# A change to a kernel

A Trainium2 kernel in raw Bass. Each change is traced through the code before it is run; then its result is given, and at the end why.

## The inputs

From the reference program:

~~~python
D_MODEL = 1024
BATCH = 1
SEQ = 256
DEPTH = 2
HEAD_DIM = 64
BRANCH_WIDTH = 256
N_HEADS_A = 4
IDX_HEADS = 4
IDX_DIM = 32
TOPK_MAX = 256
N_GROUPS_B = 4
GROUP_DIM_B = 64
CHUNK = 128
N_HEADS_C = 4
CONV_WIDTH = 3
Q_BLOCK = 128
ROPE_THETA = 10000.0
N_BRANCH = 4
N_EXPERT_GROUPS = 4
EXPERTS_PER_GROUP = 8
N_EXPERTS = N_EXPERT_GROUPS * EXPERTS_PER_GROUP
TOPK_IN_GROUP = 2
D_EXPERT = 256
MOE_BLOCK = 128
EPS = 1e-6
SPLIT_SIZES = (BRANCH_WIDTH, BRANCH_WIDTH, BRANCH_WIDTH,
               IDX_HEADS * IDX_DIM, IDX_DIM, IDX_HEADS,
               BRANCH_WIDTH, BRANCH_WIDTH,
               BRANCH_WIDTH, BRANCH_WIDTH, BRANCH_WIDTH,
               BRANCH_WIDTH, BRANCH_WIDTH, BRANCH_WIDTH,
               N_BRANCH * D_MODEL)
W_IN_COLS = sum(SPLIT_SIZES)
kernel_name = 'hybrid_gated_mixer_hmoe'
_drawn_inputs = setup_inputs
def setup_inputs(seed: int = 0) -> dict:
    key = jax.random.key(seed)
    ks = jax.random.split(key, 19)
    def nrm(k, shape, fan):
        return jax.random.normal(k, shape, jnp.float32) * fan ** -0.5
    def noise(k, shape, s):
        return jax.random.normal(k, shape, jnp.float32) * s
    return {
        'x': jax.random.normal(ks[0], (BATCH, SEQ, D_MODEL), jnp.float32),
        'positions': jnp.broadcast_to(jnp.arange(SEQ, dtype=jnp.int32), (BATCH, SEQ)),
        'norm1_g': 1.0 + noise(ks[1], (DEPTH, D_MODEL), 0.02),
        'w_in': nrm(ks[2], (DEPTH, D_MODEL, W_IN_COLS), D_MODEL),
        'sgu_ln_g': 1.0 + noise(ks[3], (DEPTH, BRANCH_WIDTH), 0.02),
        'sgu_ln_b': noise(ks[4], (DEPTH, BRANCH_WIDTH), 0.02),
        'w_spatial': nrm(ks[5], (DEPTH, N_GROUPS_B, CHUNK, CHUNK), CHUNK),
        'b_spatial': 1.0 + noise(ks[6], (DEPTH, N_GROUPS_B, CHUNK), 0.1),
        'conv_w': nrm(ks[7], (DEPTH, CONV_WIDTH, BRANCH_WIDTH), CONV_WIDTH),
        'w_branch': nrm(ks[8], (DEPTH, N_BRANCH, BRANCH_WIDTH, D_MODEL), BRANCH_WIDTH),
        'w_out': nrm(ks[9], (DEPTH, D_MODEL, D_MODEL), D_MODEL),
        'norm2_g': 1.0 + noise(ks[10], (DEPTH, D_MODEL), 0.02),
        'w_router_group': nrm(ks[11], (DEPTH, D_MODEL, N_EXPERT_GROUPS), D_MODEL),
        'b_router_group': noise(ks[12], (DEPTH, N_EXPERT_GROUPS), 0.01),
        'w_router_expert': nrm(ks[13], (DEPTH, D_MODEL, N_EXPERTS), D_MODEL),
        'b_router_expert': noise(ks[14], (DEPTH, N_EXPERTS), 0.01),
        'w_exp_gate': nrm(ks[15], (DEPTH, N_EXPERTS, D_MODEL, D_EXPERT), D_MODEL),
        'w_exp_up': nrm(ks[16], (DEPTH, N_EXPERTS, D_MODEL, D_EXPERT), D_MODEL),
        'w_exp_down': nrm(ks[17], (DEPTH, N_EXPERTS, D_EXPERT, D_MODEL), D_EXPERT),
        'norm_f_g': 1.0 + noise(ks[18], (D_MODEL,), 0.02),
    }
def setup_inputs(seed=0):
    import zlib
    import numpy as np
    out = dict(_drawn_inputs(seed))
    spreads = {}
    factors = {'sgu_ln_g': 3.628, 'sgu_ln_b': 3.573, 'b_router_group': 4.051, 'norm_f_g': 2.908}
    for name, (base, spread) in spreads.items():
        noise = np.random.default_rng([zlib.crc32(name.encode()), seed]).standard_normal(out[name].shape)
        drawn = base * np.exp(spread * noise) if base else spread * noise
        out[name] = __import__('jax').numpy.asarray(drawn.astype(out[name].dtype))
    for name, factor in factors.items():
        out[name] = (out[name] * factor).astype(out[name].dtype)
    return out
~~~

## The kernel

This version passes the check below. Parts that the changes do not touch are left out, as marked.

~~~python
import math
from contextlib import ExitStack
import numpy as np
import concourse.bass as bass
from concourse import mybir
F32 = mybir.dt.float32
F32R = mybir.dt.float32r
I32 = mybir.dt.int32
ACT = mybir.ActivationFunctionType
ALU = mybir.AluOpType
AX = mybir.AxisListType
D = 1024
# ... lines 13 to 19 left out
NH = 4
# ... lines 21 to 79 left out
PER_LAYER = dict(
    hi_done=2 * NU, lo_done=2 * NU, half_used=2 * NU, xn_act=1, xn_dve=1, tr_out=3, diag_ok=1, ir_mm=1, xT_mm=13, xT_hi=10, xT_lo=12,
    first=1, ws_T=1, ws_ready=1, block_out=22, rot_i=2, rot_a=2, idx_T=1, idx_out=1, rel_mm=2, rel_out=2,
    qk_T=1, qk_out=1, zc_mm=2, zc_out=2, zabs=4, zln=2, zarg=2, zexp=2, pT_mm=4, pT_out=4, pv_mm=4, y_out=4,
    conv_y=1, ln_var=1, ln_root=1, vn_dve=1, vn_done=1, sgu_mm=1, yb_done=1, yT_mm=3, yT_hi_out=4, yT_lo_out=4,
    la_mm=2, la_max=2, la_exp=2, gate_prod=8, gate_sum=6, mid_mm=1, wide_mm=4, x_mid=2,
# ... lines 86 to 90 left out
def build(nc, x_in, positions, norm1_g, w_in, sgu_ln_g, sgu_ln_b, w_spatial, b_spatial, conv_w, w_branch,
          w_out, norm2_g, w_rg, b_rg, w_re, b_re, w_eg, w_eu, w_ed, norm_f_g, out):
    ctx = ExitStack()
    with ctx:
# ... lines 95 to 118 left out
        y_ab, y_c = yy[:, 0], yy[:, 1]
# ... lines 120 to 139 left out
        eps_t = sb("eps_t", [P, 1])
# ... lines 141 to 143 left out
        ir_bc = y_ab[:, 0, 0:T]
# ... lines 145 to 150 left out
        qkT_a = att(0).rearrange("p (m t) -> p m t", m=4)
        zc = att(1).rearrange("p (h s) -> p h s", h=NH)
# ... lines 153 to 184 left out
        ps = ctx.enter_context(nc.psum_tensor("ps", [P, 8, 512], F32))
# ... lines 186 to 212 left out
        zexp, pT_mm, pT_out, pv_mm, y_out = (
            sem("zexp"), sem("pT_mm"), sem("pT_out"), sem("pv_mm"), sem("y_out"))
        conv_y, ln_var, ln_root, vn_dve, vn_done = (
            sem("conv_y"), sem("ln_var"), sem("ln_root"), sem("vn_dve"), sem("vn_done"))
        sgu_mm, yb_done, yT_mm, yT_hi_out, yT_lo_out = (
            sem("sgu_mm"), sem("yb_done"), sem("yT_mm"), sem("yT_hi_out"), sem("yT_lo_out"))
        la_mm, la_max, la_exp, gate_prod, gate_sum = (
            sem("la_mm"), sem("la_max"), sem("la_exp"), sem("gate_prod"), sem("gate_sum"))
# ... lines 221 to 265 left out
        def load_mixer_unit(sp, u, l):
            kind = MIXER_UNITS[u]
            s = stage(u, l)
            if kind[0] == "in":
                _, c0, n, h = kind
                dst = slot(s).rearrange("p (k n) -> p k n", k=4)[:, :, 0:n]
                src = w_in_v[l][:, 4 * h:4 * h + 4, c0:c0 + n]
            elif kind[0] == "branch":
                dst = slot(s).rearrange("p (k n) -> p k n", k=2)
                src = w_br_v[l][kind[1]]
            else:
                dst = slot(s).rearrange("p (k n) -> p k n", k=2)
                src = w_out_v[l][:, 2 * kind[1]:2 * kind[1] + 2, :]
            sp.dma_start(dst, src).then_inc(st_loaded[s], 16)
# ... lines 280 to 308 left out
        def hid_bank(e):
            return 1 if e >= NE - 2 else 4
        def down_bank(e):
            return 5 * (1 - e % 2) if e >= LASTG else 5 + e % 2
        def load_unit_halves(sp, u, l):
            _, c0, n, h = MIXER_UNITS[u]
            s = stage(u, l)
            for j, loaded in enumerate((half_loaded, st_loaded[s])):
                sp.dma_start(slot(s).rearrange("p (k n) -> p k n", k=4)[:, 2 * j:2 * j + 2, 0:n],
                             w_in_v[l][:, 4 * h + 2 * j:4 * h + 2 * j + 2, c0:c0 + n]).then_inc(loaded, 16)
        def load_gate_or_up(sp, part, e, l):
            w = pair_slot(e, l)[:, part * UNIT:(part + 1) * UNIT]
            sp.dma_start(w.rearrange("p (c f) -> p c f", c=C), (w_eg_v, w_eu_v)[part][l * NE + e])\
                .then_inc(gu_loaded[e % RP], 16)
        def load_gate_up(sp, e, l):
            for part in range(2):
                load_gate_or_up(sp, part, e, l)
        def load_last_down(sp, l):
            halves = (last_half, d_loads(NE - 1, l)[0])
            for k in range(2):
                sp.dma_start(down_slot(NE - 1, l)[:, D * k:D * k + D], w_ed_v[l * NE + NE - 1][:, k, :])\
                    .then_inc(halves[k], 16)
        def load_down(sp, e, l):
            sp.dma_start(down_slot(e, l).rearrange("p (k d) -> p k d", k=2),
                         w_ed_v[l * NE + e]).then_inc(d_loads(e, l)[0], 16)
        x_pair, x_down = ring[:, MRING * UNIT:(MRING + 2) * UNIT], ring[:, (MRING + 2) * UNIT:]
        inv_freq = (ROPE_THETA ** (-np.arange(0, HD, 2) / HD)).astype(np.float32)
        SMALL_LOADS = 3 + 3 * DEPTH
        trig = tmpP[:, :, :].rearrange("p a n -> p (a n)")
        ang, red, freq, turn = trig[:, 0:64], trig[:, 64:128], trig[:, 128:160], trig[:, 160:224]
        gain = ring[:, 0:D]
        xg = ring[:, UNIT:2 * UNIT].rearrange("p (t d) -> p t d", t=TT)
        posf = scal[:, 0:TT]
        ss, var, sd, ir, nt = (scal[:, 2 * i:2 * i + 2] for i in range(1, 6))
        top8 = scal[:, 16:24]
        lmax, lneg, lsum, linv = (scal[:, 24 + 4 * i:28 + 4 * i] for i in range(4))
        lmv = scal[:, 40:44].rearrange("p (t k) -> p t k", t=TT)
        lvar, lsd, lrs = scal[:, 44:46], scal[:, 46:48], scal[:, 48:50]
        spare, t2, irs = scal[:, 58:59], scal[:, 60:62], scal[:, 62:64]
        def square_of_x(t):
# ... lines 349 to 354 stand in the diff
            act.wait_ge(squares, 2 * q + 2)
            nc.scalar.activation(sd, ss, ACT.Sqrt, bias=eps_t[:], scale=1.0 / D).then_inc(root, 1)
        def newton(link, r, s_, mhalf_v):
            link(nc.vector.reciprocal(r, s_))
            link(nc.vector.tensor_tensor(t2, r, r, ALU.mult))
            link(nc.vector.tensor_tensor(t2, t2, mhalf_v, ALU.mult))
            return nc.vector.scalar_tensor_tensor(r, t2, 1.5, r, ALU.add, ALU.mult)
        def inverse_rms(dve, link, q):
            dve.wait_ge(squares, 2 * q + 2)
            link(nc.vector.tensor_scalar(var, ss, 1.0 / D, EPS, ALU.mult, ALU.add))
            link(nc.vector.tensor_scalar(nt, var, -0.5, None, ALU.mult))
            dve.wait_ge(root, q + 1)
            newton(link, ir, sd, nt).then_inc(inv_rms, 1)
        def g1_col(l, c):
            return gT[:, C * l + c:C * l + c + 1]
        def g2_col(l, c):
            return gT[:, C * (DEPTH + l) + c:C * (DEPTH + l) + c + 1]
        def keep_warm(k, bank_no):
            for _ in range(k):
                nc.tensor.matmul(ps[:, bank_no, 0:P], ones[:], ident[:], start=True, stop=True,
                                 skip_group_check=True)
        xp = [x[:, t, :].rearrange("p (q c) -> p c q", c=C) for t in range(TT)]
        xnp = [wide[:, t, :].rearrange("p (c q) -> p c q", c=C) for t in range(TT)]
        def bank(b, n=1):
            return ps[:, b, :] if n == 1 else ps[:, b:b + n, :]
        with nc.Block() as whole:
            @whole.tensor
            def _(pe):
                pe.wait_ge(pool_c, 2)
                keep_warm(6, 3)
                extra = pe.alloc_register("pe_extra_passes")
                passes = []
                pe.reg_mov(extra, 0)
                pe.sem_inc(x_dn, 1)
                for l in range(DEPTH):
                    L = layer_count(l)
                    mm = nc.tensor.matmul
                    def transposes(dsts, srcs, done, idn=None):
                        for k, (d_, s_) in enumerate(zip(dsts, srcs)):
                            ins = nc.tensor.transpose(d_, s_, ident[:] if idn is None else idn)
                        ins.then_inc(done, 1)
                    def three(dst, st, mv, start, stop):
                        mm(dst, st[0], mv[0], start=start, stop=False, skip_group_check=True)
                        mm(dst, st[0], mv[1], start=False, stop=False, skip_group_check=True)
                        return mm(dst, st[1], mv[0], start=False, stop=stop, skip_group_check=True)
                    def h_tile(c, t=None):
                        cols = slice(0, T) if t is None else slice(P * t, P * t + P)
                        return hT_hi[:, c, cols], hT_lo[:, c, cols]
                    def w_tile(v, k, c0, n):
                        return (half_view(split_hi[:, v % SPLITS, :], v)[:, k, c0:c0 + n],
                                half_view(split_lo[:, v % SPLITS, :], v)[:, k, c0:c0 + n])
                    def emptied(k):
                        pe.wait_ge(*L(block_out, k + 1))
                        if k in (2, 3, 4):
                            pe.wait_ge(*L(tr_out, k - 1))
                    def in_half(v, use, layout="natural", between=None):
                        b0 = 2 * (use % 2)
                        h = MIXER_UNITS[v // 2][3]
                        n = unit_cols(v // 2)
                        pe.wait_ge(*L(lo_done, v + 1))
                        chunks = [(4 * h + 2 * (v % 2) + k, k) for k in range(2)]
                        begin, end = chunks[0][0] == 0, chunks[-1][0] == C - 1
                        if begin and use >= 2:
                            emptied(use - 2)
                        outs = []
                        if layout == "natural":
                            for t in range(TT):
                                outs.append((ps[:, b0 + t, 0:n], lambda c, k, t=t: h_tile(c, t),
                                             lambda c, k: w_tile(v, k, 0, n), True))
                        elif layout == "transposed":
                            for m in range(4):
                                outs.append((ps[:, b0 + m // 2, T * (m % 2):T * (m % 2) + T],
                                             lambda c, k, m=m: w_tile(v, k, P * m, P),
                                             lambda c, k: h_tile(c), m % 2 == 0))
                        else:
                            for t in range(TT):
                                outs.append((ps[:, b0, BW * t:BW * t + BW], lambda c, k, t=t: h_tile(c, t),
                                             lambda c, k: w_tile(v, k, 0, BW), t == 0))
                            for m in range(2):
                                outs.append((ps[:, b0 + 1, T * m:T * m + T],
                                             lambda c, k, m=m: w_tile(v, k, BW + P * m, P),
                                             lambda c, k: h_tile(c), m == 0))
                        if v < 4:
                            for c, k in chunks:
                                pe.wait_ge(*L(xT_lo, XT_GROUP_OF[c] + 1))
                                for dst, st, mv, opens in outs:
                                    ins = three(dst, st(c, k), mv(c, k), begin and k == 0 and opens,
                                                end and k == 1)
# ... lines 443 to 449 stand in the diff
                        ins.then_inc(half_used, 1)
                    def in_unit(u, use, layout="natural"):
                        in_half(2 * u, use, layout)
                        in_half(2 * u + 1, use, layout)
                    def wide_unit(u, use, st, first_, last_):
                        for v in (2 * u, 2 * u + 1):
                            pe.wait_ge(*L(lo_done, v + 1))
                            final_half = v == 2 * NU - 1
                            order = [(hf, t) for hf in range(2) for t in range(TT)]
                            if final_half:
                                order.sort(key=lambda o: o[1])
                            for n, (hf, t) in enumerate(order):
                                if first_ and v % 2 == 0 and t == 0:
                                    emptied(use + hf - 2)
                                ins = three(ps[:, 2 * hf + t, :], st(v % 2, t), w_tile(v, 0, 512 * hf, 512),
                                            first_ and v % 2 == 0, last_ and v % 2 == 1)
                                if final_half and n == 1:
                                    ins.then_inc(mid_mm, 1)
                                elif first_ and last_ and v % 2 == 1 and n == 1:
                                    ins.then_inc(wide_mm, 1)
                            ins.then_inc(half_used, 1)
                    def xT_at(c):
                        at = T * ((c - 1) % 2) if c else 0
                        return ps[:, XT_BANK[XT_GROUP_OF[c]], at:at + T]
                    def x_transposes(t, c0, c1):
                        for c in range(c0, c1):
                            ins = nc.tensor.transpose(xT_at(c)[:, P * t:P * t + P], x[:, t, P * c:P * c + P], ident[:])
                            if t == TT - 1 and c == XT_GROUPS[XT_GROUP_OF[c]][-1]:
                                ins.then_inc(xT_mm, 1)
                    def logits(qk, t, b0, done):
                        w = P * (t + 1)
                        for m in range(2):
                            for r in range(2):
                                ins = mm(ps[:, b0 + r, 256 * m:256 * m + w],
                                         qk[HD * r:HD * r + HD, m, P * t:P * t + P],
                                         qk[HD * r:HD * r + HD, 2 + m, 0:w], start=(m == 0), stop=True,
                                         skip_group_check=True)
                        ins.then_inc(done, 1)
                    def p_transposes(src, t, b0):
                        for b in range(t + 1):
                            for h in range(NH):
                                ins = nc.tensor.transpose(ps[:, b0 + b, P * h:P * h + P],
                                                          src[:, h, P * b:P * b + P], ident[:])
                        ins.then_inc(pT_mm, 1)
                    def pv(v, t, b0):
                        for s_, h in enumerate((0, 2, 1, 3)):
# ... lines 496 to 500 left out
                    def y_transposes(y, b0):
                        transposes([ps[:, b0, T * k + P * t:T * k + P * t + P]
                                    for k in range(2) for t in range(TT)],
                                   [y[:, t, P * k:P * k + P] for k in range(2) for t in range(TT)], yT_mm)
                    def y_tile(ring_at):
                        return lambda k, t: (yT_hi[:, ring_at, k, P * t:P * t + P],
                                             yT_lo[:, ring_at, k, P * t:P * t + P])
# ... lines 508 to 524 left out
                    if l == 0:
                        in_unit(0, 0)
                    else:
                        in_half(0, 0, "natural", lambda: x_quarter(2))
                        x_quarter(3)
                        in_half(1, 0)
                    in_unit(1, 0)
                    in_unit(2, 1)
                    in_unit(3, 1)
# ... lines 534 to 544 left out
                    in_unit(4, 2, "transposed")
                    in_unit(5, 2, "transposed")
                    pe.wait_ge(*L(idx_out, 1))
                    pe.wait_ge(*L(ws_ready, 1))
                    for t, b0 in ((0, 4), (1, 6)):
                        w = P * (t + 1)
                        for h in range(IH):
                            dst = ps[:, 4, P * h:P * h + P] if t == 0 else ps[:, 6 + h // 2,
                                                                             T * (h % 2):T * (h % 2) + T]
                            ins = mm(dst, iqT[:, h, P * t:P * t + P], ikT[:, 0:w], start=True, stop=True,
                                     skip_group_check=True)
                        ins.then_inc(rel_mm, 1)
                    pe.wait_ge(*L(rot_a, 2))
                    pe.wait_ge(*L(rel_out, 1))
                    for m in range(4):
                        for t in range(TT):
                            ins = nc.tensor.transpose(ps[:, 4 + m // 2, T * (m % 2) + P * t:T * (m % 2) + P * t + P],
                                                      qkr[:, t, P * m:P * m + P], ident[:])
                    ins.then_inc(qk_T, 1)
                    in_unit(6, 3, "mixed")
                    in_unit(7, 3, "mixed")
                    pe.wait_ge(*L(rel_out, 2))
                    emptied(2)
                    logits(qkT_c, 0, 6, zc_mm)
                    in_unit(8, 4, "transposed")
                    in_unit(9, 4, "transposed")
                    pe.wait_ge(*L(qk_out, 1))
                    logits(qkT_c, 1, 4, zc_mm)
                    in_unit(10, 5)
                    in_unit(11, 5)
                    pe.wait_ge(*L(yT_lo_out, 1))
                    wide_unit(12, 6, y_tile(0), True, True)
                    in_unit(13, 8)
                    pe.wait_ge(*L(zexp, 1))
                    pe.wait_ge(*L(zc_out, 1))
                    p_transposes(zc, 0, 6)
                    in_unit(14, 8)
                    pe.wait_ge(*L(pT_out, 1))
                    pv(vc, 0, 7)
                    in_unit(15, 9)
                    pe.wait_ge(*L(vn_done, 1))
                    for g in range(NG):
# ... lines 587 to 607 stand in the diff
                    in_unit(20, 13)
                    pe.wait_ge(*L(la_exp, 1))
                    p_transposes(sc, 0, 6)
                    in_unit(21, 13)
                    pe.wait_ge(*L(pT_out, 3))
                    pv(vi, 0, 7)
                    pe.wait_ge(*L(la_exp, 2))
                    p_transposes(zc, 1, 4)
                    wide_unit(22, 14, y_tile(0), True, True)
                    in_unit(23, 16)
                    pe.wait_ge(*L(pT_out, 4))
                    pe.wait_ge(*L(y_out, 3))
                    pv(vi, 1, 7)
                    in_unit(24, 16)
                    pe.wait_ge(*L(y_out, 4))
                    y_transposes(y_ab, 6)
                    in_unit(25, 17)
                    in_unit(26, 17)
                    pe.wait_ge(*L(yT_lo_out, 4))
                    wide_unit(27, 18, y_tile(1), True, True)
# ... lines 628 to 634 stand in the diff
                                        for k in range(2) for t in range(TT)],
# ... lines 636 to 641 stand in the diff
                    def m_tile(u):
                        if u < 2:
                            return lambda k, t: (yT_hi[:, u, k, P * t:P * t + P], yT_lo[:, u, k, P * t:P * t + P])
                        return lambda k, t: (hT_hi[:, 2 * u + k, P * t:P * t + P],
                                             hT_hi[:, 2 * u + k - 4, P * t:P * t + P])
                    wide_unit(32, 22, m_tile(0), True, False)
                    pe.wait_ge(*L(gate_sum, 6))
                    m_transposes(4)
                    wide_unit(33, 22, m_tile(1), False, False)
                    pe.wait_ge(*L(xT_lo, 9))
                    wide_unit(34, 22, m_tile(2), False, False)
                    wide_unit(35, 22, m_tile(3), False, True)
                    pe.wait_ge(router_loaded, 16 * 2 * (l + 1))
                    keep_warm(4, 7)
                    for t in range(TT):
                        pe.wait_ge(*L(x_mid, t + 1))
                        for c in range(C):
                            ins = nc.tensor.transpose(ps[:, 4 + 2 * t + c // 4, P * (c % 4):P * (c % 4) + P],
                                                      x[:, t, P * c:P * c + P], ident[:])
                            if c % 4 == 3:
                                ins.then_inc(xT_mm, 1)
                    for t in range(TT):
                        for c in range(C):
                            if c % 4 == 0:
                                pe.wait_ge(*(L(xT_lo, 10), L(xT_lo, 11), L(xT_lo, 12), L(xT_hi, 10))[2 * t + c // 4])
                            ins = mm(ps[:, t, 0:NG + NE], hT[:, c, P * t:P * t + P], wr[:, c, :],
                                     start=(c == 0), stop=(c == C - 1), skip_group_check=True)
                        ins.then_inc(route_mm, 1)
                    keep_warm(11, 7)
                    pe.wait_ge(*L(member_ok, 1))
                    m0, m1 = member[:, 0:1, :], member[:, 1:2, :]
                    mm(ps[:, 2, 0:64], incl_T[:], member[:], start=True, stop=False, skip_group_check=True)
                    mm(ps[:, 2, 32:96], ones[:], m0.broadcast_to([P, 2, NE]), start=False, stop=False,
                       skip_group_check=True)
                    mm(ps[:, 2, 64:96], ones[:], m1, start=False, stop=True, skip_group_check=True)\
                        .then_inc(rank_mm, 1)
                    keep_warm(5, 7)
                    def gather(g, dst_done):
                        for b in range(2):
                            for c in range(4):
# ... lines 682 to 686 left out
                            if dst_done is gath_mm or b == 1:
                                ins.then_inc(dst_done, 1)
                    def gate_up(w, hg, i, b, done, second_half=None):
                        w = w.rearrange("p (s c f) -> p s c f", s=2, c=C)
                        for c in range(C):
                            if c == C // 2 and second_half is not None:
# ... lines 693 to 702 left out
                    def down(w, par, b, done, second_half=None):
                        w = w.rearrange("p (k d) -> p k d", k=2)
                        for k in range(2):
                            if k == 1 and second_half is not None:
# ... lines 707 to 861 left out
            def _(sp):
# ... lines 863 to 869 left out
                for l in range(DEPTH):
# ... lines 871 to 923 left out
                    def extra_pass(g):
                        n = sp.snap(extra)
                        for i in range(GE):
                            sp.wait_ge(x_dn, 4 * n + i + 1)
                            for part, src in enumerate((w_eg_v, w_eu_v)):
# ... lines 929 to 951 left out
            def _(act):
                act.dma_start(pos_i[:], positions[0].rearrange("(t p) -> p t", p=P),
                              allow_slow_non_contiguous=True).then_inc(pos_loaded, 16)
                for k, src in enumerate((norm1_g, norm2_g)):
# ... lines 956 to 963 left out
                for l in range(DEPTH):
# ... lines 965 to 970 left out
                    def block_evac(k, dst, b0, func=ACT.Copy, n=512):
# ... lines 972 to 975 left out
                        A(dst, ps[:, b0:b0 + 2, 0:n], func).then_inc(block_out, 1)
# ... lines 977 to 984 left out
                    def token_evac(k, dst, b0, func=ACT.Copy, n=512):
                        act.wait_ge(*L(half_used, 2 * LAST_UNIT[k] + 2))
                        for t in range(TT):
                            ins = A(dst[:, t, :], ps[:, b0 + t, 0:n], func, scale=ir[:, t:t + 1])
# ... lines 989 to 997 left out
                    def yT_high(k, at, b0):
                        act.wait_ge(*L(yT_mm, k))
                        A(yT_hi[:, at, :, :], ps[:, b0, :], ACT.Copy).then_inc(yT_hi_out, 1)
# ... lines 1001 to 1004 left out
                    def softplus(t):
                        w = P * (t + 1)
                        z, s_ = zc[:, :, 0:w], sc[:, :, 0:w]
# ... lines 1008 to 1013 left out
                    def stick_exp(t):
                        w = P * (t + 1)
                        act.wait_ge(*L(zarg, t + 1))
                        A(zc[:, :, 0:w], zc[:, :, 0:w], ACT.Exp).then_inc(zexp, 1)
# ... lines 1018 to 1054 left out
                    act.wait_ge(*L(first, 1))
                    for h in range(IH):
                        A(iqT[ID * h:ID * h + ID, h, :], ps[ID * h:ID * h + ID, 5, 0:T], ACT.Copy)
                    A(ikT, ps[:, 5, T:2 * T], ACT.Copy).then_inc(idx_out, 1)
                    hi(6)
                    act.wait_ge(*L(half_used, 2 * LAST_UNIT[2] + 2))
                    A(qkT_c[:, 0:2, :], bank(0), ACT.Copy).then_inc(block_out, 1)
                    act.wait_ge(*L(rel_mm, 1))
                    A(zc[:, 0:2, :], ps[:, 4, :], ACT.Relu).then_inc(rel_out, 1)
                    act.wait_ge(*L(rel_mm, 2))
                    A(sc[:, :, :], ps[:, 6:8, :], ACT.Relu).then_inc(rel_out, 1)
                    hi(7)
                    act.wait_ge(*L(qk_T, 1))
                    A(qkT_a, ps[:, 4:6, :], ACT.Copy).then_inc(qk_out, 1)
                    hi(8)
                    act.wait_ge(*L(half_used, 2 * LAST_UNIT[3] + 2))
                    for t in range(TT):
                        ins = A(vc[:, t, :], ps[:, 2, BW * t:BW * t + BW], ACT.Copy, scale=ir[:, t:t + 1])
                    ins.then_inc(block_out, 1)
                    hi(9)
                    hi_half(20, l)
                    softplus(0)
                    hi_half(21, l)
                    act.wait_ge(*L(half_used, 2 * LAST_UNIT[4] + 2))
                    A(cxT[:, 0:2, :], bank(0), ACT.Copy).then_inc(block_out, 1)
                    hi(11)
                    preload_gelu()
                    act.wait_ge(*L(conv_y, 1))
                    A(yT_hi[:, 0, :, :], cxT[:, 2:4, :], ACT.Copy).then_inc(yT_hi_out, 1)
                    hi(12)
                    token_evac(5, uv, 2, ACT.Gelu_apprx_tanh)
                    hi(13)
                    block_evac(6, br[:, 0, :, :], 0)
                    block_evac(7, br[:, 1, :, :], 2)
                    hi(14)
                    stick_exp(0)
                    act.wait_ge(*L(ln_var, 1))
                    A(lsd, lvar, ACT.Sqrt).then_inc(ln_root, 1)
                    hi(15)
                    p_evac(1, 0, 6)
                    softplus(1)
# ... lines 1096 to 1104 stand in the diff
                    hi(18)
                    act.wait_ge(*L(gate_prod, 2))
                    block_evac(10, br[:, 0, :, :], 0)
                    yT_high(2, 0, 5)
                    block_evac(11, br[:, 1, :, :], 2)
                    hi(19)
                    hi(20)
                    softmax_exp(0, sc)
                    token_evac(12, sig, 0, ACT.Sigmoid)
                    hi(21)
                    softmax_exp(1, zc)
                    hi(22)
                    p_evac(3, 0, 6)
                    act.wait_ge(*L(gate_sum, 1))
                    token_evac(13, sig, 2, ACT.Sigmoid)
                    hi(23)
                    act.wait_ge(*L(pv_mm, 3))
                    p_evac(4, 1, 4)
                    act.wait_ge(*L(gate_prod, 4))
                    block_evac(14, br[:, 0, :, :], 0)
                    block_evac(15, br[:, 1, :, :], 2)
                    hi(24)
                    hi(25)
                    act.wait_ge(*L(gate_sum, 2))
                    token_evac(16, sig, 0, ACT.Sigmoid)
                    hi(26)
                    yT_high(3, 1, 6)
                    hi(27)
                    act.wait_ge(*L(gate_sum, 3))
                    token_evac(17, sig, 2, ACT.Sigmoid)
                    hi(28)
                    act.wait_ge(*L(gate_prod, 6))
                    block_evac(18, br[:, 0, :, :], 0)
                    block_evac(19, br[:, 1, :, :], 2)
                    hi(29)
                    hi(30)
                    act.wait_ge(*L(gate_sum, 4))
                    token_evac(20, sig, 0, ACT.Sigmoid)
                    hi(31)
                    def mT_high(k, dst, b0):
                        for b in range(2):
                            act.wait_ge(*L(xT_mm, k + b + 2))
                            A(dst(b), ps[:, b0 + b, :], ACT.Copy).then_inc(xT_hi, 1)
                    mT_high(4, lambda b: yT_hi[:, b, :, :], 4)
                    hi(32)
                    act.wait_ge(*L(gate_sum, 5))
                    token_evac(21, sig, 2, ACT.Sigmoid)
# ... lines 1152 to 1238 left out
            def _(pool):
# ... lines 1240 to 1243 left out
                nc.gpsimd.memset(eps_t[:], EPS)
# ... lines 1245 to 1270 left out
                def layer_load(layer):
                    for k, src in enumerate((sgu_ln_g, sgu_ln_b)):
# ... lines 1273 to 1287 left out
                for l in range(DEPTH):
# ... lines 1289 to 1356 left out
                    for j in range(2, 7):
# ... lines 1358 to 1360 left out
                        nc.gpsimd.tensor_tensor(m, m, sig[:], ALU.add).then_inc(gate_sum, 1)
# ... lines 1362 to 1403 left out
            def _(dve):
# ... lines 1405 to 1446 left out
                for l in range(DEPTH):
# ... lines 1448 to 1465 left out
                    def scaled_evac(k, dst, src):
                        dve.wait_ge(*L(half_used, 2 * LAST_UNIT[k] + 2))
                        V.tensor_tensor(dst, src.rearrange("p (m t) -> p m t", m=2),
                                        ir_bc.rearrange("p (o t) -> p o t", o=1).broadcast_to([P, 2, T]),
                                        ALU.mult).then_inc(tr_out, 1)
                    def yT_low(k, at, b0):
                        dve.wait_ge(*L(yT_hi_out, k))
                        V.tensor_tensor(yT_lo[:, at, :, :].rearrange("p k t -> p (k t)"), ps[:, b0, :],
                                        yT_hi[:, at, :, :].rearrange("p k t -> p (k t)").bitcast(F32),
                                        ALU.subtract).then_inc(yT_lo_out, 1)
                    def index_score(t):
# ... lines 1477 to 1479 left out
                        for h in range(IH):
                            rel = zc[:, 0:2, :].rearrange("p a s -> p (a s)")[:, P * h:P * h + P] if t == 0 \
# ... lines 1482 to 1491 left out
                    def select_mask(t):
                        dst = score_of[t]
                        link(V.tensor_scalar(dst, dst, TAKEN / 1.5, MASKED, ALU.is_gt, ALU.mult))
                        link(V.tensor_tensor(dst, dst, mask_a[:, P:] if t == 0 else mask_a[:], ALU.add))
                    def stick_logits(t, b0):
# ... lines 1497 to 1501 left out
                        V.scalar_tensor_tensor(zc[:, :, 0:w],
# ... lines 1503 to 1506 left out
                    def stick_softplus(t):
                        w = P * (t + 1)
                        z, s_ = zc[:, :, 0:w], sc[:, :, 0:w]
                        dve.wait_ge(*L(zln, t + 1))
                        link(V.scalar_tensor_tensor(s_, z, 0.0, s_, ALU.max, ALU.add))
                    def stick_sums(t):
                        w = P * (t + 1)
                        z, s_ = zc[:, :, 0:w], sc[:, :, 0:w]
# ... lines 1515 to 1520 left out
                    def conv():
# ... lines 1522 to 1542 left out
                        V.tensor_tensor(yT_lo[:, 0, :, :], cxT[:, 2:4, :], yT_hi[:, 0, :, :].bitcast(F32),
                                        ALU.subtract).then_inc(yT_lo_out, 1)
# ... lines 1545 to 1559 left out
                    def sgu_gate():
                        dve.wait_ge(*L(sgu_mm, 1))
                        for g in range(NG):
                            cols = slice(HD * g, HD * g + HD)
                            ins = V.scalar_tensor_tensor(y_ab[:, :, cols],
# ... lines 1565 to 1567 left out
                        ins.then_inc(yb_done, 1)
# ... lines 1569 to 1571 left out
                    def sparse_logits(t, b0, buf):
                        w = P * (t + 1)
                        m = mb[:, 0:P] if t == 0 else mb[:, P:]
                        dve.wait_ge(*L(la_mm, t + 1))
# ... lines 1576 to 1585 left out
                    def y_evac_a(t):
# ... lines 1587 to 1591 left out
                        for r in range(2):
                            ins = V.tensor_tensor(
                                y_ab[:, t, :].rearrange("p (m r f) -> p r m f", m=2, r=2)[:, r],
# ... lines 1595 to 1598 left out
                    def gate(j, use):
                        hf = j % 2
                        dve.wait_ge(*L(block_out, use + 1))
                        dst = merged[:, :, 512 * hf:512 * hf + 512] if j < 2 else sig[:]
                        V.tensor_tensor(dst, sig[:], br[:, hf, :, :], ALU.mult).then_inc(gate_prod, 1)
                    def mT_low(k, dst, hi_part, b0):
                        for b in range(2):
                            dve.wait_ge(*L(xT_hi, k + b + 2))
                            V.tensor_tensor(dst(b), ps[:, b0 + b, :].rearrange("p (k t) -> p k t", k=2),
# ... lines 1608 to 1633 left out
                    lo_half(5)
                    for u in range(3, 6):
                        lo(u)
                    dve.wait_ge(*L(ir_mm, 1))
                    link(V.tensor_copy(ir_bc, ps[:, 6, 0:T]))
                    dve.wait_ge(*L(ws_T, 1))
                    V.tensor_tensor(wsT[:], bank(4).rearrange("p (g t) -> p g t", g=NG),
                                    incl_T[:].rearrange("p (o t) -> p o t", o=1).broadcast_to([P, NG, P]),
                                    ALU.mult).then_inc(ws_ready, 1)
                    lo(6)
                    scaled_evac(2, qkT_c[:, 2:4, :], bank(1))
                    index_score(0)
                    lo(7)
                    top_rounds(0, 4)
                    lo(8)
                    scaled_evac(3, bdT, bank(3))
                    index_score(1)
                    top_rounds(0, 2)
                    lo(9)
                    stick_logits(0, 6)
                    top_rounds(0, TOPK // 8 - 6)
                    select_mask(0)
                    lo(10)
                    scaled_evac(4, cxT[:, 2:4, :], bank(1))
                    lo(11)
                    conv()
                    lo(12)
                    stick_softplus(0)
                    stick_sums(0)
                    lo(13)
                    ln_stats()
                    lo(14)
                    lo_half(30)
                    stick_logits(1, 4)
                    ln_apply()
                    lo_half(31)
                    stick_softplus(1)
                    lo_half(32)
                    stick_sums(1)
                    y_evac_c(0)
# ... lines 1674 to 1681 stand in the diff
                    gate(1, 9)
                    top_rounds(1, 1)
                    lo(18)
                    yT_low(3, 0, 5)
                    top_rounds(1, 2)
                    lo(19)
                    sparse_logits(0, 6, sc)
                    top_rounds(1, TOPK // 8 - 5)
                    select_mask(1)
                    lo(20)
                    sparse_logits(1, 4, zc)
                    gate(2, 12)
                    lo(21)
                    lo(22)
                    y_evac_a(0)
                    gate(3, 13)
                    lo(23)
                    lo(24)
                    lo(25)
                    y_evac_a(1)
                    gate(4, 16)
                    lo(26)
                    yT_low(4, 1, 6)
                    lo(27)
                    gate(5, 17)
                    lo(28)
                    lo(29)
                    lo(30)
                    gate(6, 20)
                    lo(31)
                    mT_low(4, lambda b: yT_lo[:, b, :, :], lambda b: yT_hi[:, b, :, :], 4)
                    lo(32)
                    gate(7, 21)
                    dve.wait_ge(*L(gate_prod, 8))
                    m_ = merged[:, :, 512:1024]
                    V.tensor_tensor(m_, m_, sig[:], ALU.add).then_inc(gate_sum, 1)
                    lo(33)
                    mT_low(6, lambda b: hT_hi[:, 2 * b:2 * b + 2, :], lambda b: hT_hi[:, 4 + 2 * b:6 + 2 * b, :], 6)
                    lo(34)
                    lo(35)
# ... lines 1722 to 1809 left out
                    def gather_evac(dst, b):
                        return V.tensor_tensor(dst[:, 4 * b:4 * b + 4, :], bank(b).rearrange("p (c s) -> p c s", c=4),
# ... lines 1812 to 1926 left out
~~~

## The check

Each version is built for the chip and then run in the instruction-level simulator with its race detector on. The run must end, and the outputs must be finite and agree with the reference within bounds. A version can fail by a data race, a semaphore race, a deadlock, NaN or inf, wrong values, a read of memory that it has not written, or a refusal by the build. The simulator fills memory that was never written with NaN and refuses most reads of bytes that still belong to an earlier tile.

## Change 1, to the kernel above

~~~diff
--- before.py
+++ after.py
@@ -349,6 +349,8 @@
             nc.scalar.activation(wide[:, t, :], x[:, t, :], ACT.Square, accum_out=ss[:, t:t + 1]).then_inc(squares, 1)
         def preload_sqrt():
             nc.scalar.activation(spare, eps_t[:], ACT.Sqrt)
+        def preload_sigmoid():
+            nc.scalar.activation(spare, eps_t[:], ACT.Sigmoid)
         def preload_gelu():
             nc.scalar.activation(spare, eps_t[:], ACT.Gelu_apprx_tanh)
         def root_of_mean(act, q):
@@ -443,7 +445,9 @@
                                 if k == 0 and between is not None:
                                     between()
                         else:
-                            for dst, st, mv, opens in outs:
+                            for nth, (dst, st, mv, opens) in enumerate(outs):
+                                if nth == 1 and between is not None:
+                                    between()
                                 for c, k in chunks:
                                     ins = three(dst, st(c, k), mv(c, k), begin and k == 0 and opens,
                                                 end and k == 1)
@@ -587,21 +591,23 @@
                         ins = mm(ps[:, 6, P * g:P * g + P], wsT[:, g, :], vn[:, :, HD * g:HD * g + HD],
                                  start=(g == 0), stop=True, skip_group_check=True)
                     ins.then_inc(sgu_mm, 1)
+                    def second_tile():
+                        pe.wait_ge(*L(yb_done, 1))
+                        y_transposes(y_ab, 6)
+                        pe.wait_ge(*L(zexp, 2))
+                        p_transposes(zc, 1, 4)
                     in_half(32, 9)
-                    pe.wait_ge(*L(zexp, 2))
-                    p_transposes(zc, 1, 4)
-                    pe.wait_ge(*L(yb_done, 1))
-                    y_transposes(y_ab, 6)
-                    in_half(33, 9)
+                    in_half(33, 9, "natural", second_tile)
+                    pe.wait_ge(*L(yT_lo_out, 2))
+                    wide_unit(17, 10, y_tile(1), True, True)
                     pe.wait_ge(*L(pT_out, 2))
                     pe.wait_ge(*L(y_out, 1))
                     pv(vc, 1, 7)
-                    pe.wait_ge(*L(yT_lo_out, 2))
-                    wide_unit(17, 10, y_tile(1), True, True)
+                    in_half(36, 12)
                     pe.wait_ge(*L(y_out, 2))
                     y_transposes(y_c, 5)
                     logits(qkT_a, 0, 6, la_mm)
-                    in_unit(18, 12)
+                    in_half(37, 12)
                     pe.wait_ge(*L(yT_lo_out, 3))
                     logits(qkT_a, 1, 4, la_mm)
                     in_unit(19, 12)
@@ -628,7 +634,6 @@
                     in_unit(28, 20)
                     in_unit(29, 20)
                     in_unit(30, 21)
-                    pe.wait_ge(*L(gate_sum, 5))
                     def m_transposes(c0):
                         for b in range(2):
                             transposes([ps[:, 4 + c0 // 2 + b, T * k + P * t:T * k + P * t + P]
@@ -636,6 +641,7 @@
                                        [merged[:, t, P * (c0 + 2 * b + k):P * (c0 + 2 * b + k) + P]
                                         for k in range(2) for t in range(TT)], xT_mm)
                     in_half(62, 21)
+                    pe.wait_ge(*L(gate_sum, 5))
                     m_transposes(0)
                     in_half(63, 21)
                     pe.wait_ge(*L(xT_lo, 7))
@@ -1096,9 +1102,10 @@
                     hi(16)
                     hi_half(34, l)
                     stick_exp(1)
+                    preload_sigmoid()
+                    yT_high(1, 1, 6)
                     token_evac(8, sig, 0, ACT.Sigmoid)
                     p_evac(2, 1, 4)
-                    yT_high(1, 1, 6)
                     hi_half(35, l)
                     act.wait_ge(*L(gate_prod, 1))
                     token_evac(9, sig, 2, ACT.Sigmoid)
@@ -1674,8 +1681,8 @@
                     sgu_gate()
                     lo_half(33)
                     lo_half(34)
+                    yT_low(2, 1, 6)
                     gate(0, 8)
-                    yT_low(2, 1, 6)
                     lo_half(35)
                     top_rounds(1, 2)
                     y_evac_c(1)
~~~

### Trace

1. Hunks in order.
 - 349: `preload_sigmoid` writes `spare` (`scal[:, 58:59]`) from `eps_t` on ScalarE.
 - 443: the `v >= 4` branch of `in_half` calls `between` before the second entry of `outs`.
 - 587: PE order. The `y_ab` transposes (bank 6) and `zc` transposes (banks 4, 5) go inside `in_half(33)`. `wide_unit(17)` moves before `pv(vc, 1, 7)`, and half 36 moves before the `y_c` transposes (bank 5) and `logits` (banks 6, 7).
 - 628 and 636: the wait on `gate_sum` 5 moves from before `in_half(62, 21)` to after it.
 - 1096: ScalarE gets `preload_sigmoid()`, and `yT_high(1, 1, 6)` moves ahead of `token_evac(8)` and `p_evac(2)`.
 - 1674: VectorE runs `yT_low(2, 1, 6)` before `gate(0, 8)`.

2. `preload_sigmoid`. The operands are [P, 1] SBUF views, and Sigmoid is a function that `token_evac(8, sig, 0, ACT.Sigmoid)` already uses. `eps_t` is filled by `nc.gpsimd.memset(eps_t[:], EPS)`, and `preload_gelu()` reads it earlier on the same queue in each layer. Does `spare` overlap live columns? `lrs` ends at 50 and `t2` starts at 60, so no printed view covers column 58. Its other printed writers are the two older preloads on the same engine, and no printed line reads `spare`. The operand is legal and the bytes have an owner.

3. The `between` call. Unit 16 is halves 32 and 33 at use 9, so `b0 = 2`. `outs` has two natural entries: nth 0 is bank 2, nth 1 is bank 3. `second_tile` therefore runs exactly once, between them. `in_half(0, 0, "natural", ...)` of layer 1 has v = 0 and stays in the `v < 4` branch. Could the inserted transposes damage the open accumulation? The zero region is one bank by quadrants, per the Trainium skill's PSUM page; banks 4, 5 and 6 are not 2 or 3. `ins` inside `second_tile` belongs to other scopes, so `half_used` 34 still goes on the last matmul of bank 3.

4. Banks in `second_tile`. `pe.wait_ge(*L(yb_done, 1))` follows `sgu_gate`, which reads the sgu product; that was written by PE to `ps[:, 6, ...]`. The transposes then overwrite bank 6 only after that read. Banks 4 and 5 last held `logits(qkT_c, 1, 4, zc_mm)`, consumed by `stick_logits(1, 4)`. `zexp` 2 comes from `stick_exp(1)`, which waits `zarg` 2, and that belongs to the second-tile chain after `stick_logits(1, 4)`. The data in `zc` is also complete at `zexp` 2. Both waits precede their transposes in the new order too.

5. Can the three engines now block each other around half 33?
 - PE: `in_half(33)` first waits `lo_done` 34.
 - VectorE: `stick_sums(1)`, `y_evac_c(0)`, `sgu_gate()`, `lo_half(33)`, `lo_half(34)`, then `yT_low(2, 1, 6)`. `sgu_gate` needs `sgu_mm` 1, issued before `in_half(32)`. So `lo_done` 34 and `yb_done` 1 arrive without half 33.
 - ScalarE: `hi(16)`, `hi_half(34)`, `stick_exp(1)`, preload, `yT_high(1, 1, 6)`.
 The body of `hi_half` and the value of SPLITS are left out. In the passing kernel PE waited `zexp` 2 between halves 32 and 33, and `hi_half(34)` precedes that exp, so it needs at most `half_used` 33. In the new order half 32 still finishes before that point, so it is met.
 PE then gives `yT_mm` 1, ScalarE gives `yT_hi_out` 2 (conv's copy was 1), and VectorE's `yT_low(2, 1, 6)` proceeds. PE needs `zexp` 2, which stands before `yT_high` on ScalarE. No cycle.

6. ScalarE continues: `token_evac(8)` waits `half_used` 30, as units 13 and 14 (use 8) end at half 29. `p_evac(2, 1, 4)` needs the second `pT_mm`, given in `second_tile`. `hi_half(35)` needs at most half 33 used if two split slots exist, and PE finishes half 33 without it. Then `gate_prod` 1 comes from `gate(0, 8)`, whose wait is `block_out` 9, that is, `token_evac(8)`. `token_evac(9)` overwrites `sig` only after that product has read it, and waits `half_used` 34. Order and WAR hold.

7. `wide_unit(17, 10, ...)` before `pv`. It waits `yT_lo_out` 2 (conv 1, `yT_low(2)` 2). For v = 34 it calls `emptied(8)` then `emptied(9)`, meaning `block_out` 9 and 10, the two sigmoid evacuations; neither depends on `pv_mm` 2. For v = 35 it waits `lo_done` 36, and `lo_half(35)` stands on VectorE before `y_evac_c(1)`, the consumer of the moved `pv`. So the wide unit finishes before the `pv`, which then needs `pT_out` 2 and `y_out` 1, both from earlier work. Bank 7's first contents were read before `y_out` 1.

8. `in_half(36, 12)`. b0 = 0, banks 0 and 1; it waits `lo_done` 37 and `emptied(10)`, `block_out` 11. VectorE before `lo(18)`: `y_evac_c(1)` (after the `pv`), `gate(1, 9)` (`block_out` 10), `top_rounds(1, 1)`. ScalarE: `hi(18)`, wait `gate_prod` 2, `block_evac(10, br[:, 0, :, :], 0)`, then `yT_high(2, 0, 5)`. Does ScalarE reach the `yT_high`, waiting for `yT_mm` 2 that now follows half 36, before giving PE its bank? No: `block_evac(10)` precedes it and evacuates the very banks 0 and 1. `hi(18)` reaches half 37, which with two slots needs half 35, finished in the wide unit. This closes without a cycle.

9. After half 36, `y_out` 2 means `y_evac_c(1)` has read bank 7 and written `y_c`. Bank 5 was emptied by `p_evac(2)`, covered by `pT_out` 2. `logits(qkT_a, 0, 6)` overwrites bank 6, read by `yT_high(1)` and `yT_low(2)`; PE passed `yT_lo_out` 2 earlier. Half 37 needs `lo_done` 38 from `lo(18)`, before `yT_low(3, 0, 5)`. Then `yT_lo_out` 3 guards bank 5 before `logits(qkT_a, 1, 4)`. Half counts still run 34, 35, 36, 37 in order.

10. Ring 1 of `yT_hi` and `yT_lo`: its earlier printed matmul readers are the preceding layer's, and `yT_mm` 1 is raised by a later PE matmul. The TensorE page says matmuls complete in program order, so the overwrite is safe. `y_tile(1)` in the wide unit reads bytes completed at `yT_lo_out` 2.

11. `gate_sum` 5. Half 62 is the second unit of use 21 (h = 1), so it has no `begin`, and touches banks 2 and 3 only. `m_transposes(0)`, the reader of `merged`, still stands after the wait. Pool's j = 2..6 gives 5 at j = 6, the last addition to columns 0:512. VectorE runs `gate(6, 20)` before `lo(31)`, so half 62 adds no dependency backwards.

12. VectorE swap: `gate(0, 8)` is only delayed behind `yT_low`, which needs `yT_hi_out` 2 (step 5); ScalarE's `token_evac(8)` does not wait for `gate(0)`. Nothing opens.

13. No fault found. The riskiest new access is the bank 6 transpose in the middle of half 33, closed by `pe.wait_ge(*L(yb_done, 1))`; the riskiest wait is half 36 against `yT_high(2, 0, 5)`, closed by `block_evac(10, ...)` standing ahead of it. The remaining doubt sits in the omitted bodies of `hi_half`, `block_evac` and the load loop. The forecast is a pass.

Verdict before the run: it passes the check (chance of passing: 91 in 100).

### Result

The version passed the check. It also gave the right result on a Trainium2 chip.

## Why change 1 passed

A near version failed with a data race:

~~~text
PsumBankConflict: PSUM bank conflict (core 0): DVE READ(ps) and the earlier PE WRITE(ps) both use PSUM bank 7, partitions 0-31, and nothing orders them: the earlier instruction is PE instruction #672 and engine DVE is only synchronized with PE instructions through #668.
Prior Instruction I-813 :  PE Matmult out=[dt.float32@ps_set+3840:[[4096, 128], [1, 128]]] in=[dt.float32@ring_set+1592064:[[24576, 64], [1, 128]], dt.float32@ring_set+1591552:[[24576, 64], [1, 128]]] start_tensor_calc=False stop_tensor_calc=True tile_size=(64, 128) tile_position=(64, 0)  update:S[la_mm]++1
[cut]
~~~

From that version to this one:

~~~diff
--- before.py
+++ after.py
@@ -604,8 +604,8 @@
                     pe.wait_ge(*L(y_out, 1))
                     pv(vc, 1, 7)
-                    logits(qkT_a, 0, 6, la_mm)
                     in_half(36, 12)
                     pe.wait_ge(*L(y_out, 2))
                     y_transposes(y_c, 5)
+                    logits(qkT_a, 0, 6, la_mm)
                     in_half(37, 12)
                     pe.wait_ge(*L(yT_lo_out, 3))
~~~

The place most easily broken is PSUM bank 7 around the moved `pv(vc, 1, 7)`. `logits(qkT_a, 0, 6, la_mm)` writes `ps[:, b0 + r, ...]`, so with b0 = 6 and r = 0, 1 it writes banks 6 and 7. `pv` fills bank 7, and VectorE's `y_evac_c(1)` must read it first; its body is left out, so that reader is likely.

What keeps it right is that `in_half(36, 12)` and `pe.wait_ge(*L(y_out, 2))` both stand before `logits`: half 36 waits for `lo_done` 37, which VectorE raises in `lo(18)` after `y_evac_c(1)`, and `y_out` 2 comes from `y_evac_c(1)` itself.

The near version put `logits` directly after `pv`, with only `y_out` 1 waited for. The message names a matmul at offset 3840 = 7 × 512 + 256, fed from partition 64 and raising `la_mm`: the last of the four logits matmuls (m = 1, r = 1). It is PE #672, and VectorE is synchronized only through #668, likely the end of `pv`: nothing ordered the bank 7 read with those four matmuls.

The deciding rule is the PSUM page's: guard PSUM by bank and quadrant, since engines meeting there raise an error. The message states the same for partitions 0-31. This version passed in the simulator and on a chip; no chip run of the near version is shown.

The trace in hindsight. The forecast was right. Step 9 states it: `y_out` 2 "means `y_evac_c(1)` has read bank 7". It then discussed `logits(qkT_a, 0, 6)` for bank 6 only, although step 1 had listed banks 6 and 7, so the bank 7 overwrite was closed without being named. Step 13 ranked the bank 6 transposes and half 36 as riskiest, not this wait. Steps 6 and 8 rested on an assumed two split slots, while step 5 bounded the left-out body of `hi_half` from the order of the passing kernel; the pass shows no deadlock there, but does not show the slot count. The doubt over the omitted `block_evac` and load loop is settled for this run.

To carry over. When PE work is reordered around a PSUM read by VectorE, list every bank each moved matmul group writes (here `b0 + r`, two banks) and check that the wait for each bank's last reader still precedes it.
